# A change to a kernel

A Trainium2 kernel in Tile. Each change is traced through the code before it is run; then its result is given, and at the end why.

## The inputs

From the reference program:

~~~python
D_MODEL = 1024
BATCH = 1
SEQ = 256
DEPTH = 2
CHUNK = 64
Q_BLOCK = 128
N_MIXERS = 3
N_HEADS = 16
HEAD_DIM = D_MODEL // N_HEADS
INNER = N_HEADS * HEAD_DIM
IDX_HEADS = 8
IDX_DIM = 64
TOPK_MAX = 256
DIFF_HEADS = N_HEADS // 2
DIFF_DIM = HEAD_DIM
ROPE_THETA = 10000.0
LN_EPS = 1e-5
RMS_EPS = 1e-5
ALPHA = (2.0 * DEPTH) ** 0.25
BETA = (8.0 * DEPTH) ** -0.25
A_IN = 4 * INNER + IDX_HEADS * IDX_DIM + IDX_HEADS + IDX_DIM
B_IN = 4 * INNER
C_IN = 4 * INNER
N_MEM = 256
GRID_W = 64
EPS = 1e-6
FOURIER_GROUPS = 4
FOURIER_GROUP_DIM = D_MODEL // 8
FOURIER_WIDTH = FOURIER_GROUPS * FOURIER_GROUP_DIM
NA_HEADS = 4
NA_HEAD_DIM = D_MODEL // 8
NA_WIDTH = NA_HEADS * NA_HEAD_DIM
NA_KH = 8
NA_KW = 16
AB_IN_WIDTH = FOURIER_WIDTH + 3 * NA_WIDTH
AB_OUT_WIDTH = FOURIER_WIDTH + NA_WIDTH
CONV_WIDTH = 3
XA_HEADS = 4
XA_HEAD_DIM = D_MODEL // XA_HEADS
D_FF = 2 * D_MODEL
N_EVEN = (DEPTH + 1) // 2
N_ODD = DEPTH // 2
_drawn_inputs = setup_inputs
def setup_inputs(seed=0):
    out = dict(first_inputs(seed))
    for name, value in second_inputs(seed + 1).items():
        if name != "x":
            out[name + "_2"] = value
    return out
def setup_inputs(seed=0):
    import zlib
    import numpy as np
    out = dict(_drawn_inputs(seed))
    spreads = {}
    factors = {'rpb_2': 8.0, 'xa_norm_g_2': 3.354, 'ffn_conv_b_2': 3.534}
    for name, (base, spread) in spreads.items():
        noise = np.random.default_rng([zlib.crc32(name.encode()), seed]).standard_normal(out[name].shape)
        drawn = base * np.exp(spread * noise) if base else spread * noise
        out[name] = __import__('jax').numpy.asarray(drawn.astype(out[name].dtype))
    for name, factor in factors.items():
        out[name] = (out[name] * factor).astype(out[name].dtype)
    return out
~~~

## The kernel

This version passes the check below. Parts that the changes do not touch are left out, as marked.

~~~python
from contextlib import ExitStack
import numpy as np
import concourse.bass as bass
import concourse.tile as tile
from concourse import mybir
from concourse._compat import with_exitstack
F32 = mybir.dt.float32
F32R = mybir.dt.float32r
AF = mybir.ActivationFunctionType
OP = mybir.AluOpType
AX = mybir.AxisListType
S = 256
D = 1024
KT = D // 128
HEADS = 16
ALPHA = 4.0 ** 0.25
NEG = -1e30
OUT_OF_REACH = -3.0e38
TAKEN = -3.3e38
COLS = {}
_n = 0
for _name, _w in (("mem", 8), ("mix0", 8), ("mix1", 8), ("xa0", 8), ("xa1", 8), ("ffn0", 8), ("ffn1", 8),
# ... lines 23 to 25 left out
N_COLS = _n
@with_exitstack
def kernel_body(ctx: ExitStack, tc: tile.TileContext, I, out, dbg=None):
    nc = tc.nc
    V, A, T, G = nc.vector, nc.scalar, nc.tensor, nc.gpsimd
    const = ctx.enter_context(tc.tile_pool(name="const", bufs=1))
    hpool = ctx.enter_context(tc.tile_pool(name="hpool", bufs=1))
    big = ctx.enter_context(tc.tile_pool(name="big", bufs=11))
    wrp = ctx.enter_context(tc.tile_pool(name="wrp", bufs=4))
    whp = ctx.enter_context(tc.tile_pool(name="whp", bufs=5))
    wlp = ctx.enter_context(tc.tile_pool(name="wlp", bufs=5))
    sm = ctx.enter_context(tc.tile_pool(name="sm", bufs=3))
    tiny = ctx.enter_context(tc.tile_pool(name="tiny", bufs=6))
    psum = ctx.enter_context(tc.tile_pool(name="psum", bufs=1, space=bass.MemoryType.PSUM))
    ctx.enter_context(tc.manual_schedule(engines={mybir.EngineType.PE}))
    def b8(name, shape, dt=F32):
        return big.tile(shape, dt, tag="b8", name=name)
    def ps_proj(shape):
        return psum.tile(shape, F32, tag="pj", name="pj", bufs=4)
    def ps_logit(shape):
        return psum.tile(shape, F32, tag="lg", name="lg", bufs=2)
    def ps_trans(shape):
        return psum.tile(shape, F32, tag="tp", name="tp", bufs=1)
    def ps_out(shape):
        return psum.tile(shape, F32, tag="po", name="po", bufs=1)
    def s1(name, shape, dt=F32):
        return sm.tile(shape, dt, tag="s1", name=name, bufs=3)
    def s15(name, shape, dt=F32):
        return sm.tile(shape, dt, tag="s15", name=name, bufs=6)
    def s2(name, shape, dt=F32):
        return sm.tile(shape, dt, tag="s2", name=name, bufs=6)
    def s25(name, shape, dt=F32):
        return sm.tile(shape, dt, tag="s25", name=name, bufs=2)
    h = hpool.tile([128, 2, D], F32, name="h")
# ... lines 60 to 62 left out
    ident = const.tile([128, 128], F32, name="ident")
    nc.scalar.dma_start(ident, I["ident"])
    rope = const.tile([128, 2, 2, 2, 32], F32, name="rope")
    nc.scalar.dma_start(rope, I["rope"].rearrange("(t p) a b c -> p t a b c", p=128))
    cols = const.tile([128, N_COLS], F32, name="cols")
    nc.scalar.dma_start(cols, I["cols"])
    bmask = const.tile([128, 128], F32, name="bmask")
    nc.scalar.dma_start(bmask, I["bmask"])
    half = const.tile([128, 1], F32, name="half")
    V.memset(half, -0.5)
    ones = const.tile([128, 256], F32, name="ones")
    V.memset(ones, 1.0)
    def col(name, i):
        o, w = COLS[name]
        return cols[:, o + i:o + i + 1]
    def wview(name):
        return I[name].rearrange("(k p) n -> p k n", p=128)
    def weight(src):
        p, k, n = src.shape
        raw = wrp.tile([128, k, n], F32, tag="wr", name="wr")
        nc.sync.dma_start(raw, src)
        step = k // 2
        hs, ls = [], []
        for a in range(0, k, step):
            hi = whp.tile([128, step, n], F32R, tag="wh", name="wh")
            lo = wlp.tile([128, step, n], F32R, tag="wl", name="wl")
            A.activation(hi, raw[:, a:a + step], AF.Copy)
            V.tensor_tensor(lo, raw[:, a:a + step], hi.bitcast(F32), OP.subtract)
            hs.append(hi)
            ls.append(lo)
        every = slice(None)
        return (lambda i, cs=every: hs[i // step][:, i % step, cs]), (lambda i, cs=every: ls[i // step][:, i % step, cs])
    def split(hi, lo, src):
        A.activation(hi, src, AF.Copy)
        V.tensor_tensor(lo, src, hi.bitcast(F32), OP.subtract)
    def run(units):
        for u in units:
            u[1]()
    def weave(main, side):
        total = sum(u[0] for u in main)
        seen, done, j = set(), 0.0, 0
        n = len(side)
        for u in main:
            u[1]()
            done += u[0]
            if len(u) > 2:
                seen.add(u[2])
            while j < n and done * (n + 1) >= (j + 1) * total and (side[j][1] is None or side[j][1] in seen):
                side[j][0]()
                j += 1
        while j < n:
            side[j][0]()
            j += 1
    def label(units, name):
        c, f = units[-1][:2]
        units[-1] = (c, f, name)
        return units
    def proj_t(wsrc, n0, xT, evac):
        xh, xl = xT
        st = {}
        us = []
        def begin():
            st["w"] = weight(wsrc[:, :, n0:n0 + 256])
            st["ps"] = ps_proj([128, 2, 256])
        def part(f, ks, lo):
            fs = slice(f * 128, f * 128 + 128)
            (wh, wl), ps = st["w"], st["ps"]
            for k in ks:
                if lo:
                    T.matmul(ps[:, f], wl(k, fs), xh[:, k], start=False, stop=(k == KT - 1))
                else:
                    T.matmul(ps[:, f], wh(k, fs), xh[:, k], start=(k == 0), stop=False)
                    T.matmul(ps[:, f], wh(k, fs), xl[:, k], start=False, stop=False)
        def unit(i):
            f, j = divmod(i, 3)
            def go():
                if i == 0:
                    begin()
                part(f, range(KT) if j == 2 else range(4 * j, 4 * j + 4), j == 2)
                if i == 5:
                    evac(st["ps"])
            return go
        return [(870, unit(i)) for i in range(6)]
    def proj_x(wsrc, pieces, xT, evac, kc=4):
        xh, xl = xT
        c0, c1 = pieces[0][0], pieces[-1][1]
        st = {}
        us = []
        def unit(k0, t, pi):
            a, b = pieces[pi]
            cs = slice(a - c0, b - c0)
            ts = slice(t * 128, t * 128 + 128)
            def go():
                if t == 0 and pi == 0:
                    if k0 == 0:
                        st["b"] = [[ps_proj([128, d - c]) for (c, d) in pieces] for _ in range(2)]
                    st["w"] = weight(wsrc[:, k0:k0 + kc, c0:c1])
                wh, wl = st["w"]
                o = st["b"][t][pi]
                for k in range(kc):
                    T.matmul(o, xh[:, k0 + k, ts], wh(k, cs), start=(k0 + k == 0), stop=False)
                    T.matmul(o, xl[:, k0 + k, ts], wh(k, cs), start=False, stop=False)
                for k in range(kc):
                    T.matmul(o, xh[:, k0 + k, ts], wl(k, cs), start=False, stop=(k0 + k == KT - 1))
                if k0 + kc == KT and pi == len(pieces) - 1:
                    evac(t, st["b"][t])
            return (3 * kc * (b - a) * 0.422, go)
        return [unit(k0, t, pi) for k0 in range(0, KT, kc) for t in range(2) for pi in range(len(pieces))]
    def proj_out(wname, xT, groups):
        w = wview(wname)
        xh, xl = xT
        st = {"b": {}, "w": {}}
        res = []
        for gi, k0 in enumerate(groups):
            first, end = gi == 0, gi == len(groups) - 1
            order = [(t, c) for t in range(2) for c in range(2)] if end else [(t, c) for c in range(2) for t in range(2)]
            def unit(t, c, lo, k0=k0, first=first, end=end, gi=gi):
                ts = slice(t * 128, t * 128 + 128)
                def go():
                    if t == 0 and not lo:
                        st["w"][c] = weight(w[:, k0:k0 + 4, c * 512:c * 512 + 512])
                    if first and not lo:
                        st["b"][t, c] = ps_proj([128, 512])
                    wh, wl = st["w"][c]
                    o = st["b"][t, c]
                    for k in range(4):
                        if lo:
                            T.matmul(o, xh(k0 + k, ts), wl(k), start=False, stop=(end and k == 3))
                        else:
                            T.matmul(o, xh(k0 + k, ts), wh(k), start=(first and k == 0), stop=False)
                            T.matmul(o, xl(k0 + k, ts), wh(k), start=False, stop=False)
                return (860 if lo else 1720, go)
            res.append([unit(t, c, lo) for t, c in order for lo in (False, True)])
        return res, st["b"]
    def power(var):
        r = tiny.tile([128, 1], F32, name="rstd")
        G.tensor_tensor(r, var, half, OP.pow)
        return r
    def sumsq(src, ssq, c):
        junk = s2("junk", [128, 512])
        A.activation(junk, src[:, c * 512:c * 512 + 512], AF.Square, scale=1.0 / 32.0, accum_out=ssq[:, c:c + 1])
    def rms_r(ssq):
        v = tiny.tile([128, 1], F32, name="ms")
        V.tensor_scalar(v, ssq[:, 0:1], ssq[:, 1:2], 1e-6, op0=OP.add, op1=OP.add)
        return power(v)
    def trans_half(xT, s, t, q, gname):
        xh, xl = xT
        ts = slice(t * 128, t * 128 + 128)
        ps = ps_logit([128, 4, 128])
        for i in range(4):
            k = 4 * q + i
            T.transpose(ps[:, i], s[:, k * 128:k * 128 + 128], ident)
        if gname is None:
            ks = slice(4 * q, 4 * q + 4)
            split(xh[:, ks, ts], xl[:, ks, ts], ps)
        else:
            for i in range(4):
                k = 4 * q + i
                A.activation(xh[:, k, ts], ps[:, i], AF.Copy, scale=col(gname, k))
                V.scalar_tensor_tensor(xl[:, k, ts], ps[:, i], col(gname, k), xh[:, k, ts].bitcast(F32),
                                       op0=OP.mult, op1=OP.subtract)
    def new_xT():
        return b8("xh", [128, KT, 256], F32R), b8("xl", [128, KT, 256], F32R)
    def add_rms(bank, t, gname=None):
        ssq = tiny.tile([128, 2], F32, name="ssq")
        for c in range(2):
            cs = slice(c * 512, c * 512 + 512)
            V.tensor_tensor(h[:, t, cs], bank[t, c], h[:, t, cs], OP.add)
            sumsq(h[:, t], ssq, c)
        return rms_r(ssq)
    def scaled(dst, src, r):
        for c in range(2):
            cs = slice(c * 512, c * 512 + 512)
            V.tensor_scalar(dst[:, cs], src[:, cs], r, None, op0=OP.mult)
        return dst
    def add_ln(bank, t, layer, gb):
        st = tiny.tile([128, 2, 6], F32, name="bnst")
# ... lines 240 to 243 left out
        mv = tiny.tile([128, 2], F32, name="mv")
        V.bn_aggr(mv, st)
        ve = tiny.tile([128, 1], F32, name="ms")
        V.tensor_scalar(ve, mv[:, 1:2], 1e-5, None, op0=OP.add)
        r = power(ve)
        for c in range(2):
            cs = slice(c * 512, c * 512 + 512)
            V.tensor_scalar(h[:, t, cs], h[:, t, cs], mv[:, 0:1], r, op0=OP.subtract, op1=OP.mult)
            V.tensor_tensor(h[:, t, cs], h[:, t, cs], gb[:, 0, cs], OP.mult)
            V.tensor_tensor(h[:, t, cs], h[:, t, cs], gb[:, 1, cs], OP.add)
    def ln_params(layer):
        gb = b8("lngb", [128, 2, D])
        for i, nm in enumerate(("ln_g", "ln_b")):
            src = I[nm]
            nc.scalar.dma_start(gb[:, i], bass.AP(tensor=src.tensor, offset=src.offset + layer * D, ap=[[0, 128], [1, D]]))
        return gb
    def boundary(last, bank, gname, fill, ln=None):
        xT = new_xT()
        gb = ln_params(ln) if ln is not None else None
        xn = b8("xn", [128, 2, D]) if gname is not None else None
        src = {}
        def norm(t):
            if ln is not None:
                add_ln(bank, t, ln, gb)
                if gname is None:
                    src[t] = h[:, t]
                    return
                ssq = tiny.tile([128, 2], F32, name="ssq")
                for c in range(2):
                    sumsq(h[:, t], ssq, c)
                r = rms_r(ssq)
            else:
                r = add_rms(bank, t)
            src[t] = scaled(xn[:, t], h[:, t], r)
        run(last[:4])
        norm(0)
        run(last[4:])
        norm(1)
        n = len(fill)
        cut = (2 * n + 2) // 3
        a, b = fill[:cut // 3], fill[cut // 3:cut]
        run(a)
        for q in range(2):
            trans_half(xT, src[0], 0, q, gname)
        run(b)
        for q in range(2):
            trans_half(xT, src[1], 1, q, gname)
        run(fill[cut:])
        return xT
    def dump(n):
        if dbg is not None and dbg == n:
            nc.sync.dma_start(out.rearrange("(t p) d -> p t d", p=128), h)
            return True
        return False
    KV = {}
    def memory():
        mem = b8("mem", [128, 2, D])
        nc.sync.dma_start(mem, I["mem"].rearrange("(t p) d -> p t d", p=128))
        xT = KV["m"] = (b8("mh", [128, KT, 256], F32R), b8("ml", [128, KT, 256], F32R))
        us = []
        for t in range(2):
            ssq = tiny.tile([128, 2], F32, name="ssq")
# ... lines 306 to 311 left out
    def kv_units(layer):
        w = wview(f"xa_wkv{layer}")
        def lazily(us, part, nm, shape):
            f = us[0][1]
            def first():
                KV[layer, part] = b8(nm, shape)
                f()
            us[0] = (us[0][0], first)
            return us
        us = []
        for i in range(4):
            def evac(ps, i=i):
                A.activation(KV[layer, "k"][:, 2 * i:2 * i + 2], ps, AF.Copy)
# ... lines 325 to 328 left out
            def evac(t, bk, i=i):
                A.activation(KV[layer, "v"][:, t, i * 512:i * 512 + 512], bk[0], AF.Copy)
# ... lines 331 to 334 left out
    def fill(us):
        got, res = 0, []
        while filler and got < us * 1000:
            res += filler.pop(0)
            got = sum(u[0] for u in res)
        return res
    def rotate(dst, ps, t, nh):
        v = ps.rearrange("p (h a d) -> p h a d", a=2, d=32)
        tmp = s2("ropet", [128, nh, 2, 32])
        c = rope[:, t, 0][:, None].to_broadcast([128, nh, 2, 32])
        s = rope[:, t, 1][:, None].to_broadcast([128, nh, 2, 32])
        d = dst.rearrange("p (h a d) -> p h a d", a=2, d=32)
        V.tensor_tensor(d, v, c, OP.mult)
        V.tensor_tensor(tmp, v[:, :, ::-1], s, OP.mult)
        V.tensor_tensor(d, d, tmp, OP.add)
    def heads_T(dstT, f0, src, t, nf):
        ps = ps_trans([128, nf, 128])
        for i in range(nf):
            T.transpose(ps[:, i], src[:, i * 128:i * 128 + 128], ident)
        A.activation(dstT[:, f0:f0 + nf, t * 128:t * 128 + 128], ps, AF.Copy)
    SEGS = ((0, 0, 128), (1, 128, 256))
    def head_steps(weights_of, qT, kT, v, sg, gate, oh, ol):
        st = {}
        def logits(hd):
            pb, f = (hd % 2) * 64, hd // 2
            ps = ps_logit([128, 384])
            T.matmul(ps[:, 0:128], qT[pb:pb + 64, f, 0:128], kT[pb:pb + 64, f, 0:128], start=True, stop=True)
            T.matmul(ps[:, 128:384], qT[pb:pb + 64, f, 128:256], kT[pb:pb + 64, f, 0:256], start=True, stop=True)
            st["P", hd] = weights_of(ps)
        def trans(hd):
            P = st.pop(("P", hd))
            pt_ps = ps_trans([128, 384])
            for i in range(3):
                T.transpose(pt_ps[:, i * 128:i * 128 + 128], P[:, i * 128:i * 128 + 128], ident)
            pt = st["pt", hd] = s15("pt", [128, 384])
            A.activation(pt, pt_ps, AF.Copy)
        def values(hd):
            pt = st.pop(("pt", hd))
            if hd % 2 == 0:
                st["po"] = ps_out([128, 256])
            po = st["po"]
            pb, f = (hd % 2) * 64, hd // 2
            hs = slice(hd * 64, hd * 64 + 64)
            T.matmul(po[pb:pb + 64, 0:256], v[:, 0, hs], pt[:, 0:256], start=True, stop=False)
            T.matmul(po[pb:pb + 64, 128:256], v[:, 1, hs], pt[:, 256:384], start=False, stop=True)
            if hd % 2 == 1:
                og = s1("og", [128, 256])
                if gate == 1.0:
                    V.tensor_tensor(og, po, sg[:, f], OP.mult)
                else:
                    V.scalar_tensor_tensor(og, po, gate, sg[:, f], op0=OP.mult, op1=OP.mult)
                split(oh[:, f], ol[:, f], og)
        return logits, trans, values
    def pipeline(steps, heads, after, after_v):
        logits, trans, values = steps
        res = []
        for i in range(heads + 1):
            if i < heads:
                res.append((lambda i=i: logits(i), after(i)))
            if i > 0:
                res.append((lambda i=i: trans(i - 1), None))
                res.append((lambda i=i: values(i - 1), after_v(i - 1)))
        return res
    def layer_a(xT):
        w = wview("w_in_a")
        qiT = b8("qiT", [128, 4, 256])
        kiT = s1("kiT", [128, 256])
        wi = const.tile([128, 2, 8], F32, name="wi")
        irots = {}
        def idx_evac(t, bk):
            raw = s25("iraw", [128, 584])
            A.activation(raw[:, :292], bk[0], AF.Copy)
            A.activation(raw[:, 292:], bk[1], AF.Copy)
            V.tensor_scalar(wi[:, t], raw[:, 512:520], 8.0 ** -0.5, None, op0=OP.mult)
            rot = irots[t] = s25("irot", [128, 640])
            rotate(rot[:, :512], raw[:, :512], t, 8)
            rotate(rot[:, 512:576], raw[:, 520:584], t, 1)
            V.tensor_copy(rot[:, 576:640], rot[:, 512:576])
        def idx_T(t):
            heads_T(qiT, 0, irots[t][:, :512], t, 4)
            heads_T(kiT[:, None], 0, irots[t][:, 512:640], t, 1)
        mask = const.tile([128, 384], F32, name="amask")
        acc = mask
        def score(hd):
            pb, f = (hd % 2) * 64, hd // 2
            ps = ps_logit([128, 384])
            for t, o, n in SEGS:
                T.matmul(ps[:, o:o + n], qiT[pb:pb + 64, f, t * 128:t * 128 + 128], kiT[pb:pb + 64, 0:n], start=True, stop=True)
            rel = s15("lgs", [128, 384])
            A.activation(rel, ps, AF.Relu, scale=0.125)
            for t, o, n in SEGS:
                if hd == 0:
                    V.tensor_scalar(acc[:, o:o + n], rel[:, o:o + n], wi[:, t, 0:1], None, op0=OP.mult)
                else:
                    V.scalar_tensor_tensor(acc[:, o:o + n], rel[:, o:o + n], wi[:, t, hd:hd + 1], acc[:, o:o + n],
                                           op0=OP.mult, op1=OP.add)
            if hd == 7:
                V.memset(acc[0:64, 64:128], OUT_OF_REACH)
                V.memset(acc[0:64, 128 + 192:128 + 256], OUT_OF_REACH)
                for r in range(8):
                    for t, o, n in SEGS:
                        m8 = tiny.tile([128, 8], F32, name="m8")
                        V.max(m8, acc[:, o:o + n])
                        V.match_replace(acc[:, o:o + n], m8, acc[:, o:o + n], TAKEN)
                V.tensor_scalar(mask, acc, TAKEN, NEG, op0=OP.is_gt, op1=OP.mult)
        qT = b8("qT", [128, KT, 256])
        kT = b8("kT", [128, KT, 256])
        v = b8("v", [128, 2, D])
        sg = b8("sg", [128, KT, 256])
        oh = b8("oh", [128, KT, 256], F32R)
        ol = b8("ol", [128, KT, 256], F32R)
        rots = {}
        def qk_half(nm, base, c):
            def evac(t, bk):
                rot = rots[nm, c, t] = s2("rot", [128, 512])
                rotate(rot, bk[0], t, 8)
            return proj_x(w, [(base + c * 512, base + c * 512 + 512)], xT, evac)
        def qk_T(nm, c, units):
            dst = qT if nm == "q" else kT
            tr = [(440, lambda t=t: heads_T(dst, 4 * c, rots.pop((nm, c, t)), t, 4)) for t in range(2)]
            return units[:2] + [tr[0]] + units[2:3] + [tr[1] + ((nm, c),)] + units[3:]
        def v_half(c):
            def evac(t, bk):
                A.activation(v[:, t, c * 512:c * 512 + 512], bk[0], AF.Copy)
            return proj_x(w, [(2048 + c * 512, 2048 + c * 512 + 512)], xT, evac)
        def g_piece(i):
            def evac(ps):
                e = s2("sige", [128, 2, 256])
                A.activation(e, ps, AF.Tanh, scale=0.5)
                V.scalar_tensor_tensor(sg[:, 2 * i:2 * i + 2], e, 1.0, ps, op0=OP.add, op1=OP.mult)
            return label(proj_t(w, 3072 + i * 256, xT, evac), ("g", i))
        def weights_of(ps):
            lg = s15("lgs", [128, 384])
            mx = tiny.tile([128, 2], F32, name="mx")
            for t, o, n in SEGS:
                V.tensor_tensor_reduce(out=lg[:, o:o + n], in0=ps[:, o:o + n], in1=mask[:, o:o + n], scale=1.0,
                                       scalar=-3e38, op0=OP.add, op1=OP.max, accum_out=mx[:, t:t + 1])
            nm = tiny.tile([128, 2], F32, name="nm")
            V.tensor_scalar(nm, mx, -0.125, None, op0=OP.mult)
            P = s15("P", [128, 384])
            sums = tiny.tile([128, 2], F32, name="sums")
            for t, o, n in SEGS:
                A.activation(P[:, o:o + n], lg[:, o:o + n], AF.Exp, bias=nm[:, t:t + 1], scale=0.125,
                             accum_out=sums[:, t:t + 1])
            rec = tiny.tile([128, 2], F32, name="rec")
            V.reciprocal(rec, sums)
            for t, o, n in SEGS:
                V.tensor_scalar(P[:, o:o + n], P[:, o:o + n], rec[:, t:t + 1], None, op0=OP.mult)
            return P
        run(proj_x(w, [(4096, 4388), (4388, 4680)], xT, idx_evac, kc=2))
        side = [(lambda t=t: idx_T(t), None) for t in range(2)] + [(lambda i=i: score(i), None) for i in range(8)]
        weave(qk_half("k", 1024, 0) + qk_T("k", 0, qk_half("q", 0, 0)), side)
        groups, bank = proj_out("w_out_a", (lambda k, ts: oh[:, k, ts], lambda k, ts: ol[:, k, ts]), (0, 4))
        side = pipeline(head_steps(weights_of, qT, kT, v, sg, 0.5, oh, ol), HEADS,
                        lambda i: ("q", i // 8), lambda i: ("g", i // 4))
        main = (qk_T("q", 0, v_half(0)) + g_piece(0) + g_piece(1) + qk_half("k", 1024, 1) + qk_T("k", 1, qk_half("q", 0, 1))
                + qk_T("q", 1, v_half(1)) + g_piece(2) + g_piece(3) + groups[0])
        weave(main, side)
        return groups[1], bank
    def layer_b(xT):
        w = wview("w_in_b")
        qT = b8("qT", [128, KT, 256])
        kT = b8("kT", [128, KT, 256])
        v = b8("v", [128, 2, D])
        sg = b8("sg", [128, KT, 256])
        oh = b8("oh", [128, KT, 256], F32R)
        ol = b8("ol", [128, KT, 256], F32R)
        segs = ((0, 128, 0), (128, 256, 129))
        def qk_piece(nm, i):
            dst, base = (qT, 0) if nm == "q" else (kT, 1024)
            def evac(ps):
                A.activation(dst[:, 2 * i:2 * i + 2], ps, AF.Copy)
            return label(proj_t(w, base + i * 256, xT, evac), (nm, i))
        def v_half(c):
            def evac(t, bk):
                A.activation(v[:, t, c * 512:c * 512 + 512], bk[0], AF.Copy)
            return proj_x(w, [(2048 + c * 512, 2048 + c * 512 + 512)], xT, evac)
        def g_piece(i):
            def evac(ps):
                e = s2("sige", [128, 2, 256])
                A.activation(e, ps, AF.Sigmoid)
                V.tensor_tensor(sg[:, 2 * i:2 * i + 2], ps, e, OP.mult)
            return label(proj_t(w, 3072 + i * 256, xT, evac), ("g", i))
        def weights_of(ps):
            for o in (0, 256):
                V.tensor_tensor(ps[:, o:o + 128], ps[:, o:o + 128], bmask, OP.add)
            beta = s15("P", [128, 384])
            u = s15("lgs", [128, 384])
            A.activation(u, ps, AF.Sigmoid, scale=-0.125)
            A.activation(beta, ps, AF.Sigmoid, scale=0.125)
            st = s15("st", [128, 386])
            V.memset(st[:, 128:386:257], 1.0)
            for o, n, so in segs:
                V.tensor_tensor_scan(st[:, so:so + n][:, ::-1], u[:, o:o + n][:, ::-1], ones[:, :n], 1.0, OP.mult, OP.mult)
            for o, n, so in segs:
                V.tensor_tensor(beta[:, o:o + n], beta[:, o:o + n], st[:, so + 1:so + 1 + n], OP.mult)
            return beta
        run(qk_piece("k", 0) + qk_piece("q", 0))
        groups, bank = proj_out("w_out_b", (lambda k, ts: oh[:, k, ts], lambda k, ts: ol[:, k, ts]), (0, 4))
        side = pipeline(head_steps(weights_of, qT, kT, v, sg, 1.0, oh, ol), HEADS,
                        lambda i: ("q", i // 4) if i >= 4 else None, lambda i: ("g", i // 4))
        main = v_half(0)
        main += qk_piece("k", 1) + qk_piece("q", 1) + g_piece(0) + g_piece(1)
        main += qk_piece("k", 2) + qk_piece("q", 2) + qk_piece("k", 3) + qk_piece("q", 3)
        main += v_half(1) + g_piece(2) + g_piece(3) + groups[0]
        weave(main, side)
        return groups[1], bank
    def softmax(ps, scale, bias=None):
        mx = tiny.tile([128, 2], F32, name="mx")
        if bias is not None:
            lg = s2("lg2", [128, 2, 256])
            V.scalar_tensor_tensor(lg, ps, scale, bias, op0=OP.mult, op1=OP.add)
            scale = 1.0
        else:
            lg = ps
        V.tensor_reduce(mx, lg, AX.X, OP.max)
        nm = tiny.tile([128, 2], F32, name="nm")
        V.tensor_scalar(nm, mx, -scale, None, op0=OP.mult)
        P = s2("P2", [128, 2, 256])
        sums = tiny.tile([128, 2], F32, name="sums")
        for t in range(2):
            A.activation(P[:, t], lg[:, t], AF.Exp, bias=nm[:, t:t + 1], scale=scale, accum_out=sums[:, t:t + 1])
        rec = tiny.tile([128, 2], F32, name="rec")
        V.reciprocal(rec, sums)
        for t in range(2):
            V.tensor_scalar(P[:, t], P[:, t], rec[:, t:t + 1], None, op0=OP.mult)
        return P
    def trans_P(P):
        pt_ps = ps_trans([128, 2, 256])
        for t in range(2):
            for k in range(2):
                T.transpose(pt_ps[:, k, t * 128:t * 128 + 128], P[:, t, k * 128:k * 128 + 128], ident)
        pt = s2("pt2", [128, 2, 256])
        A.activation(pt, pt_ps, AF.Copy)
        return pt
    def mix0(xT):
# ... lines 571 to 577 left out
        oh = b8("oh", [128, KT, 256], F32R)
        ol = b8("ol", [128, KT, 256], F32R)
        qk = b8("naqk", [128, 8, 256])
# ... lines 581 to 583 left out
        st = {}
        def qk_piece(i):
            def evac(ps):
                A.activation(qk[:, 2 * i:2 * i + 2], ps, AF.Copy)
            return label(proj_t(w, 512 + i * 256, xT, evac), ("qk", i))
        def z_piece(i):
            def evac(ps):
                A.activation(zf[:, 2 * i:2 * i + 2], ps, AF.Copy)
            return label(proj_t(w, i * 256, xT, evac), ("z", i))
        def v_all():
            def evac(t, bk):
                A.activation(v[:, t], bk[0], AF.Copy)
            return label(proj_x(w, [(1536, 2048)], xT, evac), "v")
        def logits(hd):
            ps = ps_logit([128, 2, 256])
            for t in range(2):
                T.matmul(ps[:, t], qk[:, hd, t * 128:t * 128 + 128], qk[:, 4 + hd], start=True, stop=True)
            st["P", hd] = softmax(ps, 128.0 ** -0.5, bias[:, hd])
        def trans(hd):
            st["pt", hd] = trans_P(st.pop(("P", hd)))
        def values(hd):
            pt = st.pop(("pt", hd))
            po = ps_out([128, 256])
            for k in range(2):
                T.matmul(po, v[:, k, hd * 128:hd * 128 + 128], pt[:, k], start=(k == 0), stop=(k == 1))
            og = s1("og", [128, 256])
            V.tensor_copy(og, po)
            split(oh[:, 4 + hd], ol[:, 4 + hd], og)
        def four1(g):
            z = st["z", g] = s2("zcs", [128, 2, 256])
            ps = ps_logit([128, 2, 256])
            for t in range(2):
                T.matmul(ps[:, t], zf[:, g, t * 128:t * 128 + 128], dft_d.rearrange("p a d -> p (a d)"), start=True, stop=True)
            A.activation(z, ps, AF.Copy)
        def four2(g):
            z = st.pop(("z", g))
            po = ps_out([128, 256])
            n = 0
            for t in range(2):
                for a in range(2):
                    T.matmul(po, z[:, t, a * 128:a * 128 + 128], dft_s[:, a, t], start=(n == 0), stop=(n == 3))
                    n += 1
            og = s1("og", [128, 256])
            V.tensor_scalar(og, po, float((256.0 * 128.0) ** -0.5), None, op0=OP.mult)
            split(oh[:, g], ol[:, g], og)
        groups, bank = proj_out("w_out_ab", (lambda k, ts: oh[:, k, ts], lambda k, ts: ol[:, k, ts]), (4, 0))
        run(qk_piece(0) + qk_piece(2))
        na = pipeline((logits, trans, values), 4, lambda i: ("qk", 3) if i >= 2 else None, lambda i: "v")
        side = na + [(lambda: four1(0), ("z", 1)), (lambda: four1(1), None), (lambda: four2(0), None), (lambda: four1(2), None),
                     (lambda: four2(1), None), (lambda: four1(3), None), (lambda: four2(2), None), (lambda: four2(3), None)]
        weave(v_all() + qk_piece(1) + qk_piece(3) + z_piece(0) + z_piece(1) + groups[0], side)
        return groups[1], bank
    def conv3(dst, src, w0, w1, w2, b=None):
        if b is None:
            V.tensor_scalar(dst, src, w1, None, op0=OP.mult)
        else:
            V.tensor_scalar(dst, src, w1, b, op0=OP.mult, op1=OP.add)
        V.scalar_tensor_tensor(dst[:, 1:256], src[:, 0:255], w0, dst[:, 1:256], op0=OP.mult, op1=OP.add)
        V.scalar_tensor_tensor(dst[:, 0:255], src[:, 1:256], w2, dst[:, 0:255], op0=OP.mult, op1=OP.add)
    def mix1(xT):
        w = wview("w_in_c")
        oh = b8("oh", [128, KT, 256], F32R)
        ol = b8("ol", [128, KT, 256], F32R)
        for i in range(4):
            c = s2("gc", [128, 2, 256])
            y = s2("cy", [128, 2, 256])
            def gate_c(ps):
                A.activation(c, ps, AF.Copy)
            def conv(ps):
                V.tensor_tensor(c, ps, c, OP.mult)
                for j in range(2):
                    f = 2 * i + j
                    conv3(y[:, j], c[:, j], col("conv_c", f), col("conv_c", 8 + f), col("conv_c", 16 + f))
            def gate_b(ps):
                V.tensor_tensor(y, ps, y, OP.mult)
                split(oh[:, 2 * i:2 * i + 2], ol[:, 2 * i:2 * i + 2], y)
            run(proj_t(w, 1024 + i * 256, xT, gate_c) + proj_t(w, 2048 + i * 256, xT, conv) + proj_t(w, i * 256, xT, gate_b))
        groups, bank = proj_out("w_out_c", (lambda k, ts: oh[:, k, ts], lambda k, ts: ol[:, k, ts]), (0, 4))
        run(groups[0])
        return groups[1], bank
    def cross(layer, xT):
        w = wview(f"xa_wq{layer}")
        kT, v = KV[layer, "k"], KV[layer, "v"]
        qT = b8("qT", [128, KT, 256])
        oh = b8("oh", [128, KT, 256], F32R)
        ol = b8("ol", [128, KT, 256], F32R)
        st = {}
        def q_piece(hd):
            def evac(ps):
                A.activation(qT[:, 2 * hd:2 * hd + 2], ps, AF.Copy)
            return label(proj_t(w, hd * 256, xT, evac), hd)
        def logits(hd):
            ps = ps_logit([128, 2, 256])
            for t in range(2):
                for k in range(2):
                    T.matmul(ps[:, t], qT[:, 2 * hd + k, t * 128:t * 128 + 128], kT[:, 2 * hd + k], start=(k == 0), stop=(k == 1))
            st["P", hd] = softmax(ps, 1.0 / 16.0)
        def trans(hd):
            st["pt", hd] = trans_P(st.pop(("P", hd)))
        def values(hd):
            pt = st.pop(("pt", hd))
            po = ps_out([128, 2, 256])
            for j in range(2):
                for k in range(2):
                    T.matmul(po[:, j], v[:, k, hd * 256 + j * 128:hd * 256 + j * 128 + 128], pt[:, k], start=(k == 0), stop=(k == 1))
            og = s2("og2", [128, 2, 256])
            V.tensor_copy(og, po)
            split(oh[:, 2 * hd:2 * hd + 2], ol[:, 2 * hd:2 * hd + 2], og)
        groups, bank = proj_out(f"xa_wo{layer}", (lambda k, ts: oh[:, k, ts], lambda k, ts: ol[:, k, ts]), (0, 4))
        run(q_piece(0))
        side = pipeline((logits, trans, values), 4, lambda i: i if i > 0 else None, lambda i: None)
        weave(q_piece(1) + q_piece(2) + q_piece(3) + groups[0], side)
        return groups[1], bank
    def ffn(layer, xT):
        w = wview(f"ffn_w_up{layer}")
        hid = [[b8("hh", [128, KT, 256], F32R), b8("hl", [128, KT, 256], F32R)] for _ in range(2)]
        for i in range(8):
            y = s2("cy", [128, 2, 256])
            def conv(ps):
                for j in range(2):
                    f = 2 * i + j
                    conv3(y[:, j], ps[:, j], col(f"conv_w{layer}", f), col(f"conv_w{layer}", 16 + f),
                          col(f"conv_w{layer}", 32 + f), col(f"conv_b{layer}", f))
                A.activation(y, y, AF.Gelu)
            def gate(ps):
                V.tensor_tensor(y, ps, y, OP.mult)
                hh, hl = hid[i // 4]
                s = slice(2 * i % 8, 2 * i % 8 + 2)
                split(hh[:, s], hl[:, s], y)
            run(proj_t(w, 2048 + i * 256, xT, conv) + proj_t(w, i * 256, xT, gate))
        groups, bank = proj_out(f"ffn_w_down{layer}",
                                (lambda k, ts: hid[k // 8][0][:, k % 8, ts], lambda k, ts: hid[k // 8][1][:, k % 8, ts]),
                                (0, 4, 8, 12))
        for g in groups[:-1]:
            run(g)
        return groups[-1], bank
    def final(last, bank):
        fg = b8("fg", [128, D])
        src = I["final_g"]
        nc.scalar.dma_start(fg, bass.AP(tensor=src.tensor, offset=src.offset, ap=[[0, 128], [1, D]]))
        o = out.rearrange("(t p) d -> p t d", p=128)
        ys = b8("ys", [128, 2, D])
        for t in range(2):
            run(last[4 * t:4 * t + 4])
            r = add_rms(bank, t)
            for c in range(2):
                cs = slice(c * 512, c * 512 + 512)
                V.scalar_tensor_tensor(ys[:, t, cs], h[:, t, cs], r, fg[:, cs], op0=OP.mult, op1=OP.mult)
                nc.sync.dma_start(o[:, t, cs], ys[:, t, cs])
    xT = new_xT()
    for t in range(2):
        for q in range(2):
            trans_half(xT, h[:, t], t, q, None)
    last, bank = layer_a(xT)
    for f in memory():
        f()
    filler.extend(kv_units(0))
    xT = boundary(last, bank, None, fill(10), ln=0)
    if dump(1):
        return
    last, bank = layer_b(xT)
    xT = boundary(last, bank, "mix0", fill(10), ln=1)
    if dump(2):
        return
    last, bank = mix0(xT)
    xT = boundary(last, bank, "xa0", fill(99))
    if dump(3):
        return
    last, bank = cross(0, xT)
    filler.extend(kv_units(1))
    xT = boundary(last, bank, "ffn0", fill(12))
    if dump(4):
        return
    last, bank = ffn(0, xT)
# ... lines 758 to 760 left out
    last, bank = mix1(xT)
# ... lines 762 to 764 left out
    last, bank = cross(1, xT)
# ... lines 766 to 768 left out
    last, bank = ffn(1, xT)
# ... lines 770 to 810 left out
def kernel(**inputs):
    import concourse.bacc as _bacc
    from concourse.bass_utils import run_bass_kernel_spmd as _run
    nc = _bacc.Bacc("TRN2", target_bir_lowering=False, num_devices=1)
    arrays = {f"in_{k}_dram": v for k, v in _arrays(inputs).items()}
    ins = {k[3:-5]: nc.dram_tensor(k, v.shape, mybir.dt.from_np(v.dtype), kind="ExternalInput").ap()
           for k, v in arrays.items()}
    out = nc.dram_tensor("out_0_dram", (S, D), F32, kind="ExternalOutput").ap()
    with tile.TileContext(nc) as tc:
        kernel_body(tc, ins, out)
    r = _run(nc, [arrays], core_ids=[0])
    return r.results[0]["out_0_dram"].reshape(1, S, D)
~~~

## The check

Each version is built for the chip and then run in the instruction-level simulator with its race detector on. The run must end, and the outputs must be finite and agree with the reference within bounds. A version can fail by a data race, a semaphore race, a deadlock, NaN or inf, wrong values, a read of memory that it has not written, or a refusal by the build. The simulator fills memory that was never written with NaN and refuses most reads of bytes that still belong to an earlier tile. Tile gives a tile its slot at its first write; tiles of one tag take their slots in the order in which the code first writes them, while other ready work may be reordered; a deadlock over slots is found when the kernel is built.

## Change 1, to the kernel above

~~~diff
--- before.py
+++ after.py
@@ -98,21 +98,55 @@
     def run(units):
         for u in units:
             u[1]()
-    def weave(main, side):
-        total = sum(u[0] for u in main)
-        seen, done, j = set(), 0.0, 0
-        n = len(side)
+    def weave(main, jobs, pace=0, window=2):
+        now, seen = 0.0, {}
+        pos = [0] * len(jobs)
+        ready = [0.0] * len(jobs)
+        last0 = -1e9
+        n = len(jobs)
+        def due(j, force):
+            i = pos[j]
+            if i == len(jobs[j]) or (j and pos[j - 1] <= i and pos[j - 1] < len(jobs[j - 1])):
+                return None
+            if i == 0 and j >= window and pos[j - window] < 2 and len(jobs[j - window]) > 1:
+                return None
+            f, c, d, lab = jobs[j][i]
+            if lab is not None and lab not in seen:
+                return None
+            r = ready[j] + d
+            if lab is not None:
+                r = max(r, seen[lab] + 1500)
+            if i == 0:
+                r = max(r, last0 + pace)
+            return r
+        def step(force=False):
+            nonlocal now, last0
+            best = None
+            for j in range(n):
+                r = due(j, force)
+                if r is not None and (force or r <= now):
+                    key = (r,) if force else (-pos[j], r)
+                    if best is None or key < best[0]:
+                        best = (key, j, r)
+            if best is None:
+                return False
+            _, j, r = best
+            f, c, d, lab = jobs[j][pos[j]]
+            f()
+            if pos[j] == 0:
+                last0 = max(now, r if force else now)
+            now = max(now, r) + c
+            pos[j] += 1
+            ready[j] = now
+            return True
         for u in main:
             u[1]()
-            done += u[0]
+            now += u[0]
             if len(u) > 2:
-                seen.add(u[2])
-            while j < n and done * (n + 1) >= (j + 1) * total and (side[j][1] is None or side[j][1] in seen):
-                side[j][0]()
-                j += 1
-        while j < n:
-            side[j][0]()
-            j += 1
+                seen[u[2]] = now
+            step()
+        while step(True):
+            pass
     def label(units, name):
         c, f = units[-1][:2]
         units[-1] = (c, f, name)
@@ -148,26 +182,28 @@
         c0, c1 = pieces[0][0], pieces[-1][1]
         st = {}
         us = []
-        def unit(k0, t, pi):
+        def unit(k0, t, pi, j):
             a, b = pieces[pi]
             cs = slice(a - c0, b - c0)
             ts = slice(t * 128, t * 128 + 128)
             def go():
-                if t == 0 and pi == 0:
+                if t == 0 and pi == 0 and j == 0:
                     if k0 == 0:
                         st["b"] = [[ps_proj([128, d - c]) for (c, d) in pieces] for _ in range(2)]
                     st["w"] = weight(wsrc[:, k0:k0 + kc, c0:c1])
                 wh, wl = st["w"]
                 o = st["b"][t][pi]
-                for k in range(kc):
-                    T.matmul(o, xh[:, k0 + k, ts], wh(k, cs), start=(k0 + k == 0), stop=False)
-                    T.matmul(o, xl[:, k0 + k, ts], wh(k, cs), start=False, stop=False)
-                for k in range(kc):
-                    T.matmul(o, xh[:, k0 + k, ts], wl(k, cs), start=False, stop=(k0 + k == KT - 1))
-                if k0 + kc == KT and pi == len(pieces) - 1:
+                hk = kc // 2
+                for k in range(kc) if j == 2 else range(j * hk, j * hk + hk):
+                    if j < 2:
+                        T.matmul(o, xh[:, k0 + k, ts], wh(k, cs), start=(k0 + k == 0), stop=False)
+                        T.matmul(o, xl[:, k0 + k, ts], wh(k, cs), start=False, stop=False)
+                    else:
+                        T.matmul(o, xh[:, k0 + k, ts], wl(k, cs), start=False, stop=(k0 + k == KT - 1))
+                if k0 + kc == KT and pi == len(pieces) - 1 and j == 2:
                     evac(t, st["b"][t])
-            return (3 * kc * (b - a) * 0.422, go)
-        return [unit(k0, t, pi) for k0 in range(0, KT, kc) for t in range(2) for pi in range(len(pieces))]
+            return (kc * (b - a) * 0.422, go)
+        return [unit(k0, t, pi, j) for k0 in range(0, KT, kc) for t in range(2) for pi in range(len(pieces)) for j in range(3)]
     def proj_out(wname, xT, groups):
         w = wview(wname)
         xh, xl = xT
@@ -176,23 +212,23 @@
         for gi, k0 in enumerate(groups):
             first, end = gi == 0, gi == len(groups) - 1
             order = [(t, c) for t in range(2) for c in range(2)] if end else [(t, c) for c in range(2) for t in range(2)]
-            def unit(t, c, lo, k0=k0, first=first, end=end, gi=gi):
+            def unit(t, c, j, k0=k0, first=first, end=end):
                 ts = slice(t * 128, t * 128 + 128)
                 def go():
-                    if t == 0 and not lo:
+                    if t == 0 and j == 0:
                         st["w"][c] = weight(w[:, k0:k0 + 4, c * 512:c * 512 + 512])
-                    if first and not lo:
+                    if first and j == 0:
                         st["b"][t, c] = ps_proj([128, 512])
                     wh, wl = st["w"][c]
                     o = st["b"][t, c]
-                    for k in range(4):
-                        if lo:
+                    for k in range(4) if j == 2 else range(2 * j, 2 * j + 2):
+                        if j == 2:
                             T.matmul(o, xh(k0 + k, ts), wl(k), start=False, stop=(end and k == 3))
                         else:
                             T.matmul(o, xh(k0 + k, ts), wh(k), start=(first and k == 0), stop=False)
                             T.matmul(o, xl(k0 + k, ts), wh(k), start=False, stop=False)
-                return (860 if lo else 1720, go)
-            res.append([unit(t, c, lo) for t, c in order for lo in (False, True)])
+                return (860, go)
+            res.append([unit(t, c, j) for t, c in order for j in range(3)])
         return res, st["b"]
     def power(var):
         r = tiny.tile([128, 1], F32, name="rstd")
@@ -275,9 +311,9 @@
             else:
                 r = add_rms(bank, t)
             src[t] = scaled(xn[:, t], h[:, t], r)
-        run(last[:4])
+        run(last[:6])
         norm(0)
-        run(last[4:])
+        run(last[6:])
         norm(1)
         n = len(fill)
         cut = (2 * n + 2) // 3
@@ -385,16 +421,10 @@
                     V.scalar_tensor_tensor(og, po, gate, sg[:, f], op0=OP.mult, op1=OP.mult)
                 split(oh[:, f], ol[:, f], og)
         return logits, trans, values
-    def pipeline(steps, heads, after, after_v):
+    def chains(steps, heads, after, after_v, costs, wait):
         logits, trans, values = steps
-        res = []
-        for i in range(heads + 1):
-            if i < heads:
-                res.append((lambda i=i: logits(i), after(i)))
-            if i > 0:
-                res.append((lambda i=i: trans(i - 1), None))
-                res.append((lambda i=i: values(i - 1), after_v(i - 1)))
-        return res
+        return [[(lambda i=i: logits(i), costs[0], 0, after(i)), (lambda i=i: trans(i), costs[1], wait, None),
+                 (lambda i=i: values(i), costs[2], 1700, after_v(i))] for i in range(heads)]
     def layer_a(xT):
         w = wview("w_in_a")
         qiT = b8("qiT", [128, 4, 256])
@@ -482,14 +512,14 @@
                 V.tensor_scalar(P[:, o:o + n], P[:, o:o + n], rec[:, t:t + 1], None, op0=OP.mult)
             return P
         run(proj_x(w, [(4096, 4388), (4388, 4680)], xT, idx_evac, kc=2))
-        side = [(lambda t=t: idx_T(t), None) for t in range(2)] + [(lambda i=i: score(i), None) for i in range(8)]
-        weave(qk_half("k", 1024, 0) + qk_T("k", 0, qk_half("q", 0, 0)), side)
+        jobs = [[(lambda t=t: idx_T(t), 550, 1800, None)] for t in range(2)] + [[(lambda i=i: score(i), 650, 1500 if i == 0 else 0, None)] for i in range(8)]
+        weave(qk_half("k", 1024, 0) + qk_T("k", 0, qk_half("q", 0, 0)), jobs)
         groups, bank = proj_out("w_out_a", (lambda k, ts: oh[:, k, ts], lambda k, ts: ol[:, k, ts]), (0, 4))
-        side = pipeline(head_steps(weights_of, qT, kT, v, sg, 0.5, oh, ol), HEADS,
-                        lambda i: ("q", i // 8), lambda i: ("g", i // 4))
+        jobs = chains(head_steps(weights_of, qT, kT, v, sg, 0.5, oh, ol), HEADS,
+                      lambda i: ("q", i // 8), lambda i: ("g", i // 4), (650, 330, 350), 5500)
         main = (qk_T("q", 0, v_half(0)) + g_piece(0) + g_piece(1) + qk_half("k", 1024, 1) + qk_T("k", 1, qk_half("q", 0, 1))
                 + qk_T("q", 1, v_half(1)) + g_piece(2) + g_piece(3) + groups[0])
-        weave(main, side)
+        weave(main, jobs, pace=4000)
         return groups[1], bank
     def layer_b(xT):
         w = wview("w_in_b")
@@ -531,13 +561,13 @@
             return beta
         run(qk_piece("k", 0) + qk_piece("q", 0))
         groups, bank = proj_out("w_out_b", (lambda k, ts: oh[:, k, ts], lambda k, ts: ol[:, k, ts]), (0, 4))
-        side = pipeline(head_steps(weights_of, qT, kT, v, sg, 1.0, oh, ol), HEADS,
-                        lambda i: ("q", i // 4) if i >= 4 else None, lambda i: ("g", i // 4))
+        jobs = chains(head_steps(weights_of, qT, kT, v, sg, 1.0, oh, ol), HEADS,
+                      lambda i: ("q", i // 4) if i >= 4 else None, lambda i: ("g", i // 4), (650, 330, 350), 5500)
         main = v_half(0)
         main += qk_piece("k", 1) + qk_piece("q", 1) + g_piece(0) + g_piece(1)
         main += qk_piece("k", 2) + qk_piece("q", 2) + qk_piece("k", 3) + qk_piece("q", 3)
         main += v_half(1) + g_piece(2) + g_piece(3) + groups[0]
-        weave(main, side)
+        weave(main, jobs, pace=4000)
         return groups[1], bank
     def softmax(ps, scale, bias=None):
         mx = tiny.tile([128, 2], F32, name="mx")
@@ -628,10 +658,9 @@
             split(oh[:, g], ol[:, g], og)
         groups, bank = proj_out("w_out_ab", (lambda k, ts: oh[:, k, ts], lambda k, ts: ol[:, k, ts]), (4, 0))
         run(qk_piece(0) + qk_piece(2))
-        na = pipeline((logits, trans, values), 4, lambda i: ("qk", 3) if i >= 2 else None, lambda i: "v")
-        side = na + [(lambda: four1(0), ("z", 1)), (lambda: four1(1), None), (lambda: four2(0), None), (lambda: four1(2), None),
-                     (lambda: four2(1), None), (lambda: four1(3), None), (lambda: four2(2), None), (lambda: four2(3), None)]
-        weave(v_all() + qk_piece(1) + qk_piece(3) + z_piece(0) + z_piece(1) + groups[0], side)
+        jobs = chains((logits, trans, values), 4, lambda i: ("qk", 3) if i >= 2 else None, lambda i: "v", (860, 440, 860), 5500)
+        fourier = [[(lambda g=g: four1(g), 860, 0, ("z", 1)), (lambda g=g: four2(g), 1720, 1500, None)] for g in range(4)]
+        weave(v_all() + qk_piece(1) + qk_piece(3) + z_piece(0) + z_piece(1) + groups[0], jobs + fourier)
         return groups[1], bank
     def conv3(dst, src, w0, w1, w2, b=None):
         if b is None:
@@ -691,8 +720,8 @@
             split(oh[:, 2 * hd:2 * hd + 2], ol[:, 2 * hd:2 * hd + 2], og)
         groups, bank = proj_out(f"xa_wo{layer}", (lambda k, ts: oh[:, k, ts], lambda k, ts: ol[:, k, ts]), (0, 4))
         run(q_piece(0))
-        side = pipeline((logits, trans, values), 4, lambda i: i if i > 0 else None, lambda i: None)
-        weave(q_piece(1) + q_piece(2) + q_piece(3) + groups[0], side)
+        jobs = chains((logits, trans, values), 4, lambda i: i if i > 0 else None, lambda i: None, (1720, 440, 1720), 5000)
+        weave(q_piece(1) + q_piece(2) + q_piece(3) + groups[0], jobs)
         return groups[1], bank
     def ffn(layer, xT):
         w = wview(f"ffn_w_up{layer}")
@@ -724,7 +753,7 @@
         o = out.rearrange("(t p) d -> p t d", p=128)
         ys = b8("ys", [128, 2, D])
         for t in range(2):
-            run(last[4 * t:4 * t + 4])
+            run(last[6 * t:6 * t + 6])
             r = add_rms(bank, t)
             for c in range(2):
                 cs = slice(c * 512, c * 512 + 512)
~~~

### Trace

1. Hunks in order.
- `weave`: side steps become jobs with costs, delays, labels, `pace` and `window`. It sets the PE program order of everything woven.
- `proj_x`: three units per (k0, t, piece), `j` 0 and 1 for the hi part, 2 for the lo part; `pj` banks, `wh`/`wl`.
- `proj_out`: three units of 860 instead of 1720+860; same banks.
- `boundary`, `final`: slices 4 become 6.
- `pipeline` becomes `chains`: logits, trans, values per head; tags `lg`, `tp`, `po`, `s15`.
- `layer_a`, `layer_b`, `mix0`, `cross`: callers pass jobs; `pace=4000` in the first two.

2. `proj_x`: does every k get each product once? For kc=4, hk=2: j=0 covers k 0,1, j=1 covers 2,3, j=2 all four with `wl`. For kc=2, hk=1. `start` is met only at k0+k=0 in j=0, `stop` only at the last lo product. The weights and banks are made at t=0, pi=0, j=0. `evac` needs j==2. In `idx_evac` the last piece is pi=1, so both banks are complete. Closed by the condition `pi == len(pieces) - 1 and j == 2`.

3. `proj_out`: order (t,c) outside, j inside, so a last group has 12 units. The first six are t=0, c=0 and 1, exactly what `run(last[:6])` and `run(last[6 * t:6 * t + 6])` take. `weight` per c is made at t=0, j=0. Closed.

4. `qk_T` slices `units[:2]` and `[2:3]` out of 12 units. The rotations it pops were stored by the preceding projection's `evac`, which is already traced. Closed by `rots.pop((nm, c, t))` following that projection.

5. `weave`: `due` makes step i of job j follow step i of job j-1. `window` holds logits(j) until `pos[j - 2]` is 2, meaning trans(j-2) is emitted. Nothing holds logits or trans back for values. Values carries the label `("g", i // 4)`. Question: can many `pt` tiles be alive before values is allowed? `pt` comes from `s15`, `bufs=6`, shared with `lgs`, `P` and `st`. The removed `pipeline` list put values(i-1) before logits(i+1), so a waiting values stopped everything behind it.

6. `layer_a`, heads 0 to 7: `("q",0)` is seen early in `v_half(0)`, and `("g",0)` comes nine units of 864 plus six of 870 later, about 13000 plus side costs. With pace 4000 and wait 5500 about three trans are emitted before values(0). Head use is `lgs`, `P`, `pt`: three `pt`, one `P`, two for the next logits is six. The second half has the same shape with `v_half(1)` and `g_piece(2)`. No cycle is shown there, and heads 0-7 finish long before `groups[0]`.

7. `layer_b`: a head's logits takes `u`, `beta` and `st` together: `u` feeds the scan into `st`, and `beta` is multiplied by `st` last. So three slots are needed at once. First trips (now after each side step): logits0 1514, logits1 5621, trans0 7680, logits2 10058, trans1 12117, logits3 14501, trans2 16571, trans3 20381. `("q",1)` is seen at 24731, so logits4 runs at 26471. `("g",0)` is seen at 30601.

8. Is head 4 the failure? pt0 to pt3 are live, `u4` and `beta4` fill six, `st4` waits. logits5 runs at 30601. values0 is ready at 32101 and runs at 32121; trans4 is ready only at 32621. PE reaches values0 first, pt0 is freed and `st4` gets its slot. This trip closes, by 500 units of model time.

9. Middle trips: values1 to 3 at 33341, 34561, 35781; trans4 37001, trans5 38201, logits6 39401, values4 and 5 at 40921 and 42141, logits7 44231, trans6 45751, values6 47821, trans7 50781, values7 52851. Heads 0-7 are done, and `oh[:, 0:4]` is ready for `groups[0]`. `("q",2)` is seen at 51981.

10. Heads 8 on: values needs `("g",2)`, but main now runs `k3`, `q3`, `v_half(1)`, then `g_piece(2)`. logits8 54071, logits9 58201, trans8 60591, logits10 62661, `("q",3)` and trans9 65051, logits11 67110, trans10 69488, logits12 71547, trans11 73925, logits13 75984, trans12 78362. Here `v_half(1)` ends.

11. `g_piece(2)`: unit 1 at 79562; unit 2 at 80432 brings logits14; unit 3 at 81952, trans13 is ready at 82134; unit 4 at 82822 emits trans13. The label `("g",2)` is set at unit 6, and values8 waits another 1500. So trans13 stands before values8 in PE order for certain.

12. Slots then, in write order. At logits12: pt8, pt9, pt10, P11, `u12`, `beta12` fill six; trans11 frees P11 for `st12`; `u12` and `st12` then end and pt11 gets a place. At logits13: pt8-pt11, P12, `u13` fill six; trans12 frees P12 for `beta13`. Now pt8, pt9, pt10, pt11, `u13`, `beta13` hold all six, and `st13` needs a seventh. `u13` ends only when the scan has written `st13`, `beta13` only after trans13. The four `pt` end only at values8 to values11.

13. Can anything break it? PE is under `manual_schedule`, so its order is the code's. trans13 reads P13, which needs `st13`. `st13` needs a slot from values8 at the earliest, which PE reaches only after trans13. pt12 is also behind `st13` in the tag, and it holds the one `tp` bank that trans13 writes. Reordering on ScalarE or VectorE frees no slot, since every holder waits on PE or on `st13`. The cycle closes.

14. `mix0` and `cross` use tags of `s2` with four heads and no long label gap in `cross`; part of `mix0` is left out. They come after `layer_b`, and wrong data there would be met only in a run.

15. Weighing: the slices, accumulation flags and early heads hold. The unlimited lead of trans over values exhausts `s15` at head 13 of `layer_b`, independent of timing on the chip because the PE order is fixed when the code is traced. The forecast is a deadlock over slots, found at the build.

Verdict before the run: it deadlocks (chance of passing: 5 in 100).

### Result

The version deadlocked.

~~~text
DeadlockException: Deadlock detected!
Tile lngb_3398 (needed by I-3399, InstDMACopy from kernel.py::294) is waiting for a slot of tag 'b8' of pool 'big' (bufs=11); all of that tag's slots are held by kT_2039, kmT_1889, mh_1706, ml_1707, oh_2042, ol_2043, qT_2038, sg_2041, v_2040, xh_1782, xl_1783.
Tile st_3095 (needed by I-3096, InstMemset from kernel.py::556) is waiting for a slot of tag 's15' of pool 'sm' (bufs=6); all of that tag's slots are held by P_3091, lgs_3092, pt_2925, pt_2979, pt_3028, pt_3075.
Tile wr_3526 (needed by I-3527, InstDMACopy from kernel.py::83) is waiting for a slot of tag 'wr' (without tag= or offset=, a tile's tag is its name) of pool 'wrp' (bufs=4); all of that tag's slots are held by wr_3306, wr_3360, wr_3402, wr_3424.
Tile wh_3362 (needed by I-3364, InstActivation from kernel.py::89) is waiting for a slot of tag 'wh' (without tag= or offset=, a tile's tag is its name) of pool 'whp' (bufs=5); all of that tag's slots are held by wh_3122, wh_3216, wh_3220, wh_3308, wh_3312.
Tile wl_3313 (needed by I-3315, InstTensorTensor from kernel.py::90) is waiting for a slot of tag 'wl' (without tag= or offset=, a tile's tag is its name) of pool 'wlp' (bufs=5); all of that tag's slots are held by wl_3119, wl_3123, wl_3217, wl_3221, wl_3309.
If the tiles on a line above must be live at the same time, raise bufs= for their tag or give some of them another tag.
  line 848, in kernel: with tile.TileContext(nc) as tc:
~~~

## Trying a fix

Steps 12 and 13 found it. `st_3095` is `st13` of `layer_b`; the `s15` holders `P_3091`, `lgs_3092`, `pt_2925`, `pt_2979`, `pt_3028`, `pt_3075` are `beta13`, `u13`, pt8 to pt11. `due` must bound the lead of trans over values, which covers both layers without more SBUF.

~~~diff
--- before.py
+++ after.py
@@ -108,4 +108,6 @@
             i = pos[j]
             if i == len(jobs[j]) or (j and pos[j - 1] <= i and pos[j - 1] < len(jobs[j - 1])):
+                return None
+            if i == 1 and j >= 4 and len(jobs[j]) > 2 and pos[j - 4] < len(jobs[j - 4]):
                 return None
             if i == 0 and j >= window and pos[j - window] < 2 and len(jobs[j - window]) > 1:
~~~

Trans(j) now follows values(j-4) in PE order, so at most three older `pt` remain beside the `lgs`, `P` and `st` of one head: six slots. Values never waits on a later trans, so the forced loop still drains. Layer_b heads 0 to 7 keep their order and precede `groups[0]`; jobs shorter than three steps are exempt. The remaining risk is a fault behind `layer_b`, chiefly in mix0's order or left-out lines. Chance of passing: 84 in 100.

The patched version passed the check.

The pass confirms that bounding the lead of trans over values clears the circle and that no second fault in `mix0`, the left-out lines or elsewhere stood behind it for this check; the patched version was not run on a chip. It cures the fault. It gives up the part of the overlap in which trans runs four or more heads ahead of values. A larger `bufs` for `s15` is another place to look, if SBUF has room; it was not tried, and it would not bound the lead.

## Why change 1 failed

Tiles of one tag are first written in code order, and PE, under `manual_schedule`, runs in code order. A slot that only a later PE step frees therefore cannot serve a tile whose data an earlier PE step waits for. This comes from the code and the check's rules on slots. Before the change, `pipeline` put `values(i - 1)` before `logits(i + 1)`, so a `values` waiting for its label held back every step behind it in the list and `pt` tiles could not pile up.

On a chip. The build stops while the instructions are being ordered, so no program exists and nothing reaches a chip.

The trace in hindsight. The forecast was right. Steps 12 and 13 decided it and hold: the count of seven tiles for six slots fits the kinds of tile in the message, and the circle follows from the fixed PE order. Step 11 holds too, with `trans13` emitted at 82822 ahead of `values8`. The message prints no head, so head 13 rests on that recount. Step 14 rests partly on the left-out lines of `mix0`. The new condition never acts in `mix0` or `cross`, which have four head jobs and otherwise jobs of two steps, so the patched version's pass settles that doubt for the check.

To carry over. When a change lets early stages of a chain run ahead of a label-gated last stage on an engine with fixed order, count at each trip the tiles of the shared tag that wait for that stage, and add every temporary the next early stage needs at once, against `bufs`. Where the count is too high, look at the order: the build deadlocks if the early step that needs those temporaries stands before the last stage that would free a slot, as `trans13` does before `values8`. At head 4 the count is also seven, but `values0` stands before `trans4` and frees a slot.
